# A change to a kernel

A Trainium2 kernel in raw Bass. Each change is traced through the code before it is run; then its result is given, and at the end why.

## The inputs

From the reference program:

~~~python
D_MODEL = 1024
BATCH = 1
SEQ = 256
DEPTH = 1
DEC_BATCH = 8
DEC_SEQ = 8
PAST_LEN = 1024
PAGE_SIZE = 128
H_A = 4
DK_A = 64
DV_A = 2 * DK_A
ROPE_THETA = 10000.0
Q_BLOCK = 128
H_M = 4
DH_M = 128
CONV_W = 4
M_CHUNK = 64
N_EXP = 32
TOP_K = 4
D_FF = D_MODEL
SWIGLU_LIMIT = 7.0
SWIGLU_ALPHA = 1.702
MOE_BLOCK = 128
EPS = 1e-6
W_QA = H_A * 2 * DK_A
W_VA = H_A * DV_A
W_M = H_M * DH_M
SPLIT_SIZES = (W_QA, W_QA, W_VA, W_M, W_M, W_M, W_M, 2 * H_M, D_MODEL, D_MODEL)
D_IN = sum(SPLIT_SIZES)
SPLIT_POINTS = tuple(sum(SPLIT_SIZES[: i + 1]) for i in range(len(SPLIT_SIZES) - 1))
kernel_name = "hybrid_diffattn_mlstm_moe_adaln_step"
F32 = jnp.float32
~~~

The reference program's inputs, by name, type and shape:

~~~text
x_prompt: float32 [1, 256, 1024]
x_sample: float32 [8, 8, 1024]
c_prompt: float32 [1, 1024]
c_sample: float32 [8, 1024]
cache_k: float32 [1, 80, 128, 4, 2, 64]
cache_v: float32 [1, 80, 128, 4, 128]
state_conv: float32 [1, 8, 3, 1024]
state_C: float32 [1, 8, 4, 128, 128]
state_n: float32 [1, 8, 4, 128]
state_m: float32 [1, 8, 4]
page_table: int32 [8, 8]
w_ada: float32 [1, 1024, 6144]
b_ada: float32 [1, 6144]
g_norm1: float32 [1, 1024]
g_norm2: float32 [1, 1024]
w_in: float32 [1, 1024, 5640]
b_gates: float32 [1, 8]
lambda_q1: float32 [1, 64]
lambda_k1: float32 [1, 64]
lambda_q2: float32 [1, 64]
lambda_k2: float32 [1, 64]
g_subln: float32 [1, 128]
w_conv: float32 [1, 4, 1024]
b_conv: float32 [1, 1024]
g_mnorm: float32 [1, 4, 128]
w_up_a: float32 [1, 512, 1024]
w_up_b: float32 [1, 512, 1024]
w_out: float32 [1, 1024, 1024]
w_router: float32 [1, 1024, 32]
b_router: float32 [1, 32]
w_gu: float32 [1, 32, 1024, 2048]
b_gu: float32 [1, 32, 2048]
w_down: float32 [1, 32, 1024, 1024]
b_down: float32 [1, 32, 1024]
g_final: float32 [1024]
~~~

## The kernel

This version passes the check below. Parts that the changes do not touch are left out, as marked.

~~~python
from contextlib import ExitStack
import concourse.bass as bass
import numpy as np
from concourse import mybir
F32 = mybir.dt.float32
BF16 = mybir.dt.bfloat16
I32 = mybir.dt.int32
U32 = mybir.dt.uint32
ALU = mybir.AluOpType
ACT = mybir.ActivationFunctionType
AX = mybir.AxisListType.X
P = 128
D = 1024
KT = D // P
TP = 256
NB, TD = 8, 8
TS = NB * TD
NT = TP + TS
TILES = [(0, 128), (128, 128), (256, 64)]
H = 4
DK = 64
PAGES, PAGE = 8, 128
N_POOL = 80
NE = 32
TOPK = 4
FF = 1024
EPS = 1e-6
LAM_INIT = 0.8 - 0.6
LIMIT, ALPHA = 7.0, 1.702
BIG = -1e30
# ... lines 31 to 42 stand in the diff
    cols, at, n = [], {}, 0
    def put(name, a):
        nonlocal n
        full = np.zeros((P, a.shape[1]), np.float32)
        full[:a.shape[0]] = a
        at[name] = (n, a.shape[1])
        cols.append(full)
        n += a.shape[1]
    i = np.arange(P)
    le = (i[:, None] <= i[None, :]).astype(np.float32)
    s = np.arange(TS)
    blk = ((s[:, None] // TD == s[None, :] // TD) & (s[:, None] <= s[None, :])).astype(np.float32)
    blk128 = np.zeros((P, TS), np.float32)
# ... lines 56 to 68 stand in the diff
    put("attmask", np.concatenate([np.zeros((P, P)), np.where(i[None, :] <= i[:, None], 0, BIG)],
                                  1).astype(np.float32))
    r = np.arange(P)
# ... lines 72 to 75 left out
    pos = np.concatenate([np.arange(TP), PAGES * PAGE + np.arange(TS) % TD]).astype(np.float32)
# ... lines 77 to 80 left out
        for j, (t0, m) in enumerate(TILES):
# ... lines 82 to 84 left out
    sel = np.zeros((H, H, P), np.float32)
    for h in range(H):
        sel[h, h] = 1
    put("hsel", sel.reshape(H, -1))
    start = np.zeros(NT, bool)
# ... lines 90 to 97 stand in the diff
            return ctx.enter_context(nc.sbuf_tensor(name, shape, dt))
        def sem(name):
            return ctx.enter_context(nc.semaphore(name))
        ring = sb("ring", [P, RING, UNIT])
        xT = sb("xT", [P, KT, NT])
        hT = sb("hT", [P, KT, NT])
        keep = sb("keep", [P, n_keep])
        vecT = sb("vecT", [P, 128])
        bias_hot = sb("bias_hot", [P, SLOTS], BF16)
# ... lines 107 to 114 left out
        ints = sb("ints", [1, N_INTS], I32)
        psum = ctx.enter_context(nc.psum_tensor("psum", [P, 8, 512], F32))
        def const(name, rows=P):
# ... lines 118 to 123 stand in the diff
                self.at = start
            def take(self, *shape):
                m = int(np.prod(shape))
                v = region[:, self.at:self.at + m]
                self.at += m
                assert self.at <= REGION, self.at
                if len(shape) == 2:
                    v = v.rearrange("p (a b) -> p a b", a=shape[0])
                if len(shape) == 3:
# ... lines 133 to 139 stand in the diff
        kT = A.take(H, NT)
        q_rot = A.take(2, 512)
        k_rot = A.take(3, 512)
# ... lines 143 to 199 left out
        E = Area(0)
        h2_tok = E.take(3, D)
        accT = E.take(KT, NT)
# ... lines 203 to 224 stand in the diff
        top8 = E.take(3, 8)
        idxf = E.take(3, 8)
        ew = E.take(3, 4)
        esum = E.take(3)
        b_rt = E.take(NE)
        w_rt = E.take(KT, NE)
# ... lines 231 to 243 stand in the diff
        V_ADA, V_G1, V_G2, V_GF, V_WC, V_BC, V_GS, V_GM = 0, 48, 56, 64, 72, 104, 112, 113
        LAM, NLAM, COEF, GS = small[:, 0:4], small[:, 4:5], small[:, 5:6], small[:, 6:7]
        MX, LS, RC = small[:, 8:12], small[:, 12:16], small[:, 16:20]
# ... lines 247 to 251 left out
        unit_landed = [sem(f"unit_landed{i}") for i in range(RING)]
# ... lines 253 to 256 left out
        vec_in = sem("vec_in")
        table_in = sem("table_in")
        mrows_in = sem("mrows_in")
        moe_in = sem("moe_in")
# ... lines 261 to 316 left out
        unit_read = [sem(f"unit_read{i}") for i in range(RING)]
        gate_clamped = sem("gate_clamped")
        gate_sig = sem("gate_sig")
        gs_ready = sem("gs_ready")
        up_clamped = sem("up_clamped")
        act_ready = sem("act_ready")
        act_turned = sem("act_turned")
        actT_copied = sem("actT_copied")
        bias_hot_ready = sem("bias_hot_ready")
        sel_ready = sem("sel_ready")
        gathered = sem("gathered")
        hg_copied = sem("hg_copied")
        hg_turned = sem("hg_turned")
        hgT_copied = sem("hgT_copied")
        selw_ready = sem("selw_ready")
        selw_turned = sem("selw_turned")
        selwT_copied = sem("selwT_copied")
        y_copied = sem("y_copied")
        combined = sem("combined")
        added = sem("added")
# ... lines 337 to 352 left out
        def bank(*key):
            return psum[:, groups[key][0], :]
# ... lines 355 to 388 left out
        moe_slot = [(first_slot + i) % RING for i in range(RING)]
        landed_base = [count[moe_slot[i]] for i in range(RING)]
# ... lines 391 to 413 left out
        def load_pages(engine, name):
            cache = I["cache_k" if name[0] == "K" else "cache_v"]
            dst = unit(name, PAGES)
            for g in range(PAGES):
                at = PAGES * name[1] + g
                page = engine.value_load(ints[0:1, at:at + 1], min_val=0, max_val=N_POOL - 1)
# ... lines 420 to 427 stand in the diff
            def mm(out, lhsT, rhs, start, stop):
                return pe.matmul(out, lhsT, rhs, start=start, stop=stop, skip_group_check=True)
            ident = const("ident")
            ones = const("causal")[:, P:2 * P]
# ... lines 432 to 479 left out
            pe.wait_ge(vec_in, 16 * 9)
            out = claim(pe, ALLB, "vec")
            pe.transpose(out[:, 0:117], vec_rows[0:117, :], ident[0:117, 0:117]).then_inc(full_sem("vec"), 1)
# ... lines 483 to 496 left out
            def turn_heads(name, j):
                t0, n = TILES[j]
                pe.wait_ge(rotated, (0 if name == "q" else 3) + j + 1)
                out = claim(pe, HIGH, name + "T", j)
                src = q_rot[:, j % 2, :] if name == "q" else k_rot[:, j, :]
# ... lines 502 to 615 left out
            for h in range(H):
                out = claim(pe, LOW, "oss", h)
                mm(out[:, 0:NT], ones, o_sq[:, h, :], True, True).then_inc(full_sem("oss", h), 1)
# ... lines 619 to 650 left out
            pe.transpose(out[:, 192:224], n_rows[0:32, :], ident[0:32, 0:32]).then_inc(full_sem("cs"), 1)
# ... lines 652 to 679 left out
            for h in range(H):
# ... lines 681 to 725 left out
                mm(out[:, TP:NT], ones, qe[:, 1, :], False, True).then_inc(full_sem("den", h), 1)
# ... lines 727 to 730 left out
                mm(out[:, 0:NT], ones, hsq, True, True).then_inc(full_sem("hss", h), 1)
            pe.wait_ge(c_ready, H)
            out = claim(pe, ALLB, "n_out")
            pe.transpose(out[0:36, 0:P], nT, ident).then_inc(full_sem("n_out"), 1)
# ... lines 735 to 741 left out
            for m in range(KT):
# ... lines 743 to 749 left out
                else:
                    pe.wait_ge(x1_squared, m)
                    mm(ss2[:, 0:NT], ones, x1_sq[:, m - 1, :], m == 1, False)
            last_use[("wo0", 0)] = last_use[("wo1", 0)] = full("wo", KT - 1)
            pe.wait_ge(x1_squared, KT)
# ... lines 755 to 761 stand in the diff
                    last = mm(out[NE * g:NE * g + NE, 0:NT], w_rt[:, 4 * i + g, :], hT[:, 4 * i + g, :],
                              i == 0, i == 1)
# ... lines 764 to 778 left out
            before = const("before")
# ... lines 780 to 785 left out
            last.then_inc(full_sem("pos"), 1)
# ... lines 787 to 799 left out
            upto = const("causal", NE)[:, 0:NE]
            mm(out[0:NE, 0:1], upto, plan[0:NE, 0:1], True, True)
            mm(out[0:1, NE:2 * NE], plan[0:NE, 0:1], upto, True, True).then_inc(full_sem("cum"), 1)
# ... lines 803 to 916 stand in the diff
                for j, (t0, n) in enumerate(TILES):
                    out = claim(pe, ALLB, "y", j, half)
                    for i in range(4):
                        last = pe.transpose(out[0:n, P * i:P * i + P], xT[:, 4 * half + i, t0:t0 + n], ident)
# ... lines 921 to 925 left out
        def over(ap, axis, n):
            v = ap.unsqueeze(axis)
            shape = list(v.shape)
# ... lines 929 to 931 left out
        def _(dve):
            steps = [0, dve_step]
            def step(ins):
                steps[0] += 1
                ins.then_inc(steps[1], 1)
                dve.wait_ge(steps[1], steps[0])
            iota, valid = const("iota"), const("valid")
            step(dve.memset(M0[:, 0:1], 0.0))
            norms = [0]
            def mean_square(out, src, n, *key):
                dve.tensor_scalar(out, src, 1.0 / n, EPS, ALU.mult, ALU.add).then_inc(free_sem(*key), 1)
# ... lines 943 to 976 left out
            def modulate(which, g_col, shift_m, scale_m, done):
# ... lines 978 to 987 left out
                dve.tensor_tensor(samples, samples, over(shift[:, :, 1:9], 3, TD), ALU.add)\
                    .then_inc(done, 1)
                dve.wait_ge(*own(done))
# ... lines 991 to 996 left out
            dve.wait_ge(vec_in, 16 * 9)
# ... lines 998 to 1015 left out
            for w in "qk":
                for j, (t0, n) in enumerate(TILES):
# ... lines 1018 to 1028 left out
                    dst = (q_rot[0:n, j % 2, :] if w == "q" else k_rot[0:n, j, :])\
# ... lines 1030 to 1037 left out
            for h in range(H):
                for c in range(2):
                    rows = slice(DK * c, DK * c + DK)
# ... lines 1041 to 1330 left out
            for rows in (3 * NE, 2 * NE, NE):
                step(dve.tensor_copy(gu_bias[0:rows, :], bias_f32[0:rows, :]))
                if rows > NE:
                    rest = bias_f32[0:rows - NE, :]
# ... lines 1335 to 1340 left out
            step(dve.memset(wT, 0.0))
            dve.wait_ge(*full("ss2"))
            mean_square(rstd[:], bank("ss2")[:, 0:NT], D, "ss2")
# ... lines 1344 to 1350 stand in the diff
            dve.tensor_tensor(logits[0:TS, 2, :], lg[0:TS, 2, :], b_rt[0:TS, :], ALU.add)\
                .then_inc(free_sem("logit"), 1)
            dve.wait_ge(*drained("logit"))
# ... lines 1354 to 1372 left out
            dve.wait_ge(*full("pos"))
# ... lines 1374 to 1379 left out
            rounds = pos.rearrange("p j (r e) -> p j r e", r=ROUNDS)
# ... lines 1381 to 1383 left out
            dve.tensor_tensor(plan[0:NE, 2:1 + ROUNDS], pp[0:NE, 128:129].to_broadcast([NE, ROUNDS - 1]),
                              const("rounds", NE), ALU.is_gt).then_inc(free_sem("pos"), 1)
            dve.wait_ge(*drained("pos"))
            step(dve.tensor_reduce(plan[0:NE, 1:2], plan[0:NE, 2:1 + ROUNDS], AX, ALU.add))
            dve.tensor_scalar(plan[0:NE, 0:1], plan[0:NE, 1:2], 1.0, None, ALU.add).then_inc(blocks_ready, 1)
            dve.wait_ge(*own(blocks_ready))
            dve.wait_ge(*full("cum"))
            step(dve.tensor_copy(plan[0:NE, 1:2], bank("cum")[0:NE, 0:1]))
            step(dve.tensor_scalar(ints[0:1, AT_LATER:AT_LATER + 1], bank("cum")[0:1, 2 * NE - 1:2 * NE], -1.0,
                                   None, ALU.add))
# ... lines 1394 to 1409 stand in the diff
            def slots(column):
                for j in range(3):
                    last = dve.tensor_scalar(sel[:, j, :], lanes[:, 0:SLOTS], pos[:, j, column], None,
                                             ALU.is_equal)
                last.then_inc(sel_ready, 1)
            def slot_weights(column, expert):
                for j in range(3):
                    last = dve.tensor_scalar(selw[:, j, :], lanes, pos[:, j, column], wts[:, j, expert],
                                             ALU.is_equal, ALU.mult)
                last.then_inc(selw_ready, 1)
            def hot(expert):
                dve.tensor_copy(bias_hot[0:3 * NE, :],
                                const("expert_hot", 3 * NE)[:, expert].to_broadcast([3 * NE, SLOTS]))\
                    .then_inc(bias_hot_ready, 1)
            hot(slice(0, 1))
            slots(slice(0, 1))
            dve.tensor_copy(plan_row[0:1, 0:1], plan_row[0:1, 1:2]).then_inc(tables, 1)
# ... lines 1427 to 1469 stand in the diff
            later = dve.value_load(ints[0:1, AT_LATER:AT_LATER + 1], min_val=NE - 1, max_val=MAX_BLOCKS - 1)
            with dve.Fori(0, later) as p:
                b = p + 1
                column, next_column = [dve.value_load(ints[0:1, bass.ds(b + at, 1)], min_val=0,
                                                      max_val=ROUNDS * NE - 1)
                                       for at in (AT_COLUMN, AT_COLUMN + 1)]
                expert = dve.value_load(ints[0:1, bass.ds(b + AT_EXPERT, 1)], min_val=0, max_val=NE - 1)
# ... lines 1477 to 1486 stand in the diff
            for half in range(2):
# ... lines 1488 to 1494 stand in the diff
                dve.tensor_tensor(x_s, x_s, add.rearrange("p m b t -> p m (b t)"), ALU.add)
                for i in range(4):
                    m = 4 * half + i
                    last = dve.scalar_tensor_tensor(xT[:, m, 0:TP], accT[:, m, 0:TP], gate[:, i, 0:1],
# ... lines 1499 to 1509 left out
            for j, (t0, n) in enumerate(TILES):
                for half in range(2):
                    cols = slice(512 * half, 512 * half + 512)
# ... lines 1513 to 1517 left out
        def _(act):
            def copy(out, src):
                return act.activation(out, src, ACT.Copy)
# ... lines 1521 to 1528 left out
            for j, (t0, n) in enumerate(TILES):
                for half in range(2):
                    act.wait_ge(*full("xT", j, half))
                    src = bank("xT", j, half).rearrange("p (k t) -> p k t", k=4)[:, :, 0:n]
                    copy(xT[:, 4 * half:4 * half + 4, t0:t0 + n], src).then_inc(free_sem("xT", j, half), 1)
# ... lines 1534 to 1544 left out
            def heads_T(name, j):
                t0, n = TILES[j]
                act.wait_ge(*full(name + "T", j))
                src = bank(name + "T", j).rearrange("p (h t) -> p h t", h=H)[:, :, 0:n]
                copy((qT if name == "q" else kT)[:, :, t0:t0 + n], src).then_inc(free_sem(name + "T", j), 1)
# ... lines 1550 to 1552 left out
            for j, (t0, n) in enumerate(TILES):
                act.wait_ge(*full("v", j))
                copy(va[0:n, j, :], bank("v", j)[0:n, :]).then_inc(free_sem("v", j), 1)
# ... lines 1556 to 1567 left out
            def att_output(i):
                h, qb = items[i]
                act.wait_ge(*full("PV", i))
                copy(oT[:, h, P * qb:P * qb + P], bank("PV", i)[:, 0:P]).then_inc(free_sem("PV", i), 1)
                act.wait_ge(*drained("PV", i))
            exps(0)
            for i, (h, qb) in enumerate(items):
# ... lines 1575 to 1580 left out
                copy(aT[:, i % 2, 0:n], bank("aT", i)[:, 0:n]).then_inc(free_sem("aT", i), 1)
# ... lines 1582 to 1584 left out
                if i % 2:
# ... lines 1586 to 1589 left out
                    copy(hmT[:, m, :], bank("om", m)[:, 0:NT]).then_inc(free_sem("om", m), 1)
# ... lines 1591 to 1618 left out
            for b in range(NB):
# ... lines 1620 to 1626 left out
                copy(pTn[0:TS, :], bank("pTn", b)[0:TS, 0:P]).then_inc(free_sem("pTn", b), 1)
# ... lines 1628 to 1635 left out
            def copy_ada(i):
# ... lines 1637 to 1639 left out
                copy(ada_rows[i], bank("ada", i)).then_inc(free_sem("ada", i), 1)
# ... lines 1641 to 1670 left out
            for j, (t0, n) in enumerate(TILES):
                act.wait_ge(*full("vm", j))
                copy(vm[0:n, j, :], bank("vm", j)[0:n, :]).then_inc(free_sem("vm", j), 1)
# ... lines 1674 to 1690 left out
            for h in range(H):
# ... lines 1692 to 1694 left out
                copy(bcS, bank("bc1", h)[:, 0:384]).then_inc(free_sem("bc1", h), 1)
# ... lines 1696 to 1710 left out
            copy(n_rows[0:36, :], bank("n_out")[0:36, 0:P]).then_inc(free_sem("n_out"), 1)
# ... lines 1712 to 1720 left out
            for m in range(KT):
                act.wait_ge(*drained("wo", m))
                act.activation(x1_sq[:, m, :], xT[:, m, :], ACT.Square).then_inc(x1_squared, 1)
# ... lines 1724 to 1726 left out
            copy(part_logits, bank("part_logits")[:, 0:NT]).then_inc(free_sem("part_logits"), 1)
# ... lines 1728 to 1737 left out
            for m in range(KT):
                act.wait_ge(*full("bd", m))
                copy(accT[:, m, :], bank("bd", m)[:, 0:NT]).then_inc(free_sem("bd", m), 1)
                act.wait_ge(*drained("bd", m))
            def copy_gathered(b, first):
# ... lines 1743 to 1786 stand in the diff
        def _(pool):
            c2 = I["c_sample"]
            pool.dma_start(c_rows[0:1, :], I["c_prompt"]).then_inc(c_in, 16)
            pool.dma_start(c_rows[1:9, :], c2).then_inc(c_in, 16)
            row = 0
            for name, n in (("b_ada", 48), ("g_norm1", 8), ("g_norm2", 8), ("g_final", 8), ("w_conv", 32),
                            ("b_conv", 8), ("g_subln", 1), ("g_mnorm", 4)):
# ... lines 1794 to 1800 stand in the diff
                pool.dma_start(small[0:H, 21:29], I["state_m"].rearrange("b h -> h b")).then_inc(table_in, 16)
                pool.dma_start(small[0:H, 29:30], I["b_gates"].rearrange("o h -> h o")[0:H])\
                    .then_inc(table_in, 16)
                pool.dma_start(small[0:H, 30:31], I["b_gates"].rearrange("o h -> h o")[H:2 * H])\
                    .then_inc(table_in, 16)
            for w, tile_, name in (("k", k_rot, "k"), ("v", va, "v")):
                for j, (t0, n) in enumerate(TILES):
# ... lines 1808 to 1811 left out
                    dst = O[name + "_prompt"][t0:t0 + n, :] if j < 2 else O[name + "_sample"]
                    pool.dma_start(dst, tile_[0:n, j, :]).then_inc(k_stored, 16)
# ... lines 1814 to 1820 left out
            pool.dma_start(cs_rows[0:24, :], I["state_conv"]).then_inc(mrows_in, 16)
            pool.dma_start(n_rows[0:32, :], I["state_n"]).then_inc(mrows_in, 16)
# ... lines 1823 to 1827 left out
            pool.dma_start(O["conv_prompt"], tail_rows[0:3, :]).then_inc(tail_out, 16)
            pool.dma_start(O["conv_sample"], tail_rows[3:27, :]).then_inc(tail_out, 16)
            pool.wait_ge(m_rows, 1)
            with nc.allow_non_contiguous_dma(reason="a few words"):
                pool.dma_start(O["m_prompt"], rows_t[0:H, TP - 1:TP]).then_inc(state_out, 16)
# ... lines 1833 to 1835 left out
            pool.dma_start(O["C_prompt"].rearrange("h d e -> d h e"), C_p).then_inc(state_out, 16)
# ... lines 1837 to 1839 left out
            pool.dma_start(O["n_prompt"], n_rows[0:4, :]).then_inc(state_out, 16)
            pool.dma_start(O["n_sample"], n_rows[4:36, :]).then_inc(state_out, 16)
            pool.wait_ge(state_out, 96)
# ... lines 1843 to 1848 stand in the diff
            pool.dma_start(bd_rows[0:NE, :], I["b_down"]).then_inc(moe_in, 16)
            pool.dma_start(fin_gain, I["g_final"].to_broadcast([P, D])).then_inc(gain_in, 16)
            for j, (t0, n) in enumerate(TILES):
                for half in range(2):
                    pool.wait_ge(*drained("y", j, half))
                dst = O["y_prompt"][t0:t0 + n, :] if j < 2 else O["y_sample"]
                pool.dma_start(dst, y_out[0:n, j, :]).then_inc(y_stored, 16)
            pool.wait_ge(y_stored, 48)
        @block.sync
        def _(sp):
            sp.dma_start(ints[0:1, 0:64], I["page_table"]).then_inc(page_in, 16)
            sp.dma_start(keep[:], I["const"][:, 0:n_keep]).then_inc(const_in, 16)
# ... lines 1861 to 1863 left out
            sp.dma_start(x_tok[0:TS, 2, :], I["x_sample"]).then_inc(x_in, 16)
            sp.wait_ge(page_in, 16)
            for i, (name, n_dma) in enumerate(units):
                if i == 0:
                    sp.wait_ge(c_in, 32)
                if i == 4:
                    sp.wait_ge(vec_in, 16 * 9)
# ... lines 1871 to 1879 left out
                s = slot_of[name]
                if name[0] == "K":
                    load_pages(sp, name)
# ... lines 1883 to 1900 stand in the diff
            with sp.Fori(1, NE) as e:
                before = sp.value_load(ints[0:1, bass.ds(e + (AT_BLOCKS - 1), 1)], min_val=1,
                                       max_val=MAX_BLOCKS)
                expert_weights(bass.ds(e, 1), before)
# ... lines 1905 to 1923 left out
}
def kernel(**inputs):
# ... lines 1926 to 1932 stand in the diff
        a = np.ascontiguousarray(inputs[name]).reshape(shape)
        arrays["in_" + name] = a
# ... lines 1935 to 1940 stand in the diff
~~~

## The check

Each version is built for the chip and then run in the instruction-level simulator with its race detector on. The run must end, and the outputs must be finite and agree with the reference within bounds. A version can fail by a data race, a semaphore race, a deadlock, NaN or inf, wrong values, a read of memory that it has not written, or a refusal by the build. The simulator fills memory that was never written with NaN and refuses most reads of bytes that still belong to an earlier tile.

## Change 1, to the kernel above

~~~diff
--- before.py
+++ after.py
@@ -31,12 +31,15 @@
 RING = 6
 REGION = 18120
 UNIT = 4096
-SLOTS = 64
+SLOTS = 32
+GROUPS = P // SLOTS
+WIDE = FF // GROUPS
 ROUNDS = -(-NT // SLOTS)
 MAX_BLOCKS = NE + NT * TOPK // SLOTS
 AT_EXPERT = 64
-AT_COLUMN = AT_EXPERT + MAX_BLOCKS + 1
-AT_BLOCKS = AT_COLUMN + MAX_BLOCKS + 1
+N_LIST = MAX_BLOCKS + 1
+AT_COLUMN = AT_EXPERT + N_LIST
+AT_BLOCKS = AT_COLUMN + N_LIST
 AT_LATER = AT_BLOCKS + NE
 N_INTS = AT_LATER + 1
 def const_pack():
@@ -56,13 +59,9 @@
     blk128[:TS] = blk
     put("ident", np.eye(P, dtype=np.float32))
     put("causal", np.concatenate([le, np.ones((P, P), np.float32), le, blk128], 1))
-    put("before", (i[:, None] < i[None, :]).astype(np.float32))
     put("iota", np.tile(i.astype(np.float32), (P, 1)))
     put("valid", np.stack([np.ones(P), np.ones(P), i < TS], 1).astype(np.float32))
     put("blkind", (s[:, None] // TD == np.arange(NB)[None, :]).astype(np.float32))
-    put("slots", np.tile(i % SLOTS, (P, 1)).astype(np.float32))
-    put("round_start", np.tile(np.repeat(-1.0 - SLOTS * np.arange(ROUNDS), NE), (P, 1)).astype(np.float32))
-    put("rounds", np.tile(np.arange(1, ROUNDS) * SLOTS + 0.5, (P, 1)).astype(np.float32))
     put("expert_hot", np.concatenate([np.tile(np.eye(NE), (4, 1)), np.zeros((4 * NE, 1))],
                                      1).astype(np.float32))
     keep = n
@@ -90,8 +89,13 @@
     start[[0] + [TP + TD * b for b in range(NB)]] = True
     put("carry", np.tile(np.where(start, 0, 1).astype(np.float32), (H, 1)))
     put("drop", np.tile(np.where(start, BIG, 0).astype(np.float32), (H, 1)))
-    return np.concatenate(cols, 1), at, keep
-def build(nc, I, O, const_at, n_const, n_keep):
+    late = n
+    put("before", (i[:, None] < i[None, :]).astype(np.float32))
+    put("slots", np.tile(i % SLOTS, (P, 1)).astype(np.float32))
+    put("round_start", np.tile(np.repeat(-1.0 - SLOTS * np.arange(ROUNDS), NE), (P, 1)).astype(np.float32))
+    put("rounds", np.tile(np.arange(1, ROUNDS) * SLOTS + 0.5, (P, 1)).astype(np.float32))
+    return np.concatenate(cols, 1), at, keep, late
+def build(nc, I, O, const_at, n_const, n_keep, n_late):
     ctx = ExitStack()
     with ctx:
         def sb(name, shape, dt=F32):
@@ -118,6 +122,8 @@
             a, m = const_at[name]
             if a + m <= n_keep:
                 return keep[0:rows, a:a + m]
+            if a >= n_late:
+                return late_const[0:rows, a - n_late:a - n_late + m]
             return front_const[0:rows, a - n_keep:a - n_keep + m]
         class Area:
             def __init__(self, start):
@@ -133,7 +139,7 @@
                     v = v.rearrange("p (a b c) -> p a b c", a=shape[0], b=shape[1])
                 return v
         front_area = Area(0)
-        front_const = front_area.take(n_const - n_keep)
+        front_const = front_area.take(n_late - n_keep)
         A = Area(front_area.at)
         va = A.take(3, 512)
         qT = A.take(H, NT)
@@ -203,22 +209,24 @@
         fin_at = E.at
         fin_sq = Area(fin_at).take(KT, NT)
         bias_f32 = Area(E.at + KT * NT).take(2 * FF)
-        act_g = E.take(512)
-        act_s = E.take(512)
-        act_u = E.take(512)
-        hg_rows = E.take(512)
-        y_rows = E.take(512)
-        actT = E.take(4, P)
-        hgT = E.take(4, P)
+        act_g = E.take(WIDE)
+        act_s = E.take(WIDE)
+        act_u = E.take(WIDE)
+        hg_rows = E.take(WIDE)
+        y_rows = E.take(WIDE)
+        actT = E.take(2, P)
+        hgT = E.take(2, P)
+        fin_junk = E.take(512)
+        fin_add = E.take(512)
         sel = E.take(3, SLOTS)
         selw = E.take(3, P)
         selwT = E.take(NT)
         E.at = max(E.at, fin_at + KT * NT + 2 * FF)
+        late_const = E.take(n_const - n_late)
         logits = E.take(3, NE)
         mask = E.take(3, NE)
         wts = E.take(3, NE)
         eq = E.take(3, NE)
-        pos = E.take(3, ROUNDS * NE)
         part_logits = E.take(NT)
         hot4 = E.take(3, TOPK, NE)
         hot4w = E.take(3, TOPK, NE)
@@ -231,13 +239,14 @@
         wT = E.take(NT)
         bd_rows = E.take(D)
         plan = E.take(2 + ROUNDS)
-        begun = E.take(MAX_BLOCKS + 1)
-        plan_row = E.take(MAX_BLOCKS + 1)
+        begun = E.take(N_LIST)
+        plan_row = E.take(N_LIST)
         fin_ss = E.take(6)
         fin_rstd = E.take(3)
         fin_gain = E.take(D)
         x1_sq = Area(REGION - KT * NT).take(KT, NT)
         assert E.at <= REGION - KT * NT
+        pos = E.take(3, ROUNDS * NE)
         y_out = h2_tok
         top_ix = sb("top_ix", [P, 3, 8], U32)
         gu_bias = oT[:].rearrange("p h t -> p (h t)").bitcast(BF16)[0:3 * NE, 0:2 * FF]
@@ -420,8 +429,7 @@
                 engine.dma_start(dst[:, g, :], cache[bass.ds(page, 1), :, :].rearrange("o p c -> p (o c)"))\
                     .then_inc(landed(name)[0], 16)
         KEY_PAGES = {"act": (0, 1, 5, 7), "dve": (2, 3, 4, 6)}
-        B_GATE, B_UP, B_Y, B_HG, B_ACT_T, B_SEL_T, B_HG_T = 0, 1, 2, 3, 4, 5, 6
-        B_SUM = (6, 4)
+        B_GATE, B_UP, B_Y, B_HG, B_SUM = 0, 1, 2, 3, 4
         block = ctx.enter_context(nc.Block())
         @block.tensor
         def _(pe):
@@ -755,7 +763,7 @@
             mm(ss2[:, 0:NT], ones, x1_sq[:, KT - 1, :], False, True).then_inc(full_sem("ss2"), 1)
             pe.wait_ge(h2_ready, 1)
             pe.wait_ge(h_shifted, 2 * KT)
-            pe.wait_ge(moe_in, 48)
+            pe.wait_ge(moe_in, 64)
             out = claim(pe, ALLB, "part_logits")
             for i in range(2):
                 for g in range(4):
@@ -803,114 +811,118 @@
             down_bias(range(2, 4))
             pe.wait_ge(begun_ready, 1)
             out = claim(pe, ALLB, "list")
-            mm(out[0:1, 0:MAX_BLOCKS + 1], ones[0:NE, 0:1], begun[0:NE, :], True, True)
-            mm(out[0:1, 64:64 + MAX_BLOCKS + 1], plan[0:NE, 0:1], begun[0:NE, :], True, True)\
+            mm(out[0:1, 0:N_LIST], ones[0:NE, 0:1], begun[0:NE, :], True, True)
+            mm(out[0:1, P:P + N_LIST], plan[0:NE, 0:1], begun[0:NE, :], True, True)\
                 .then_inc(full_sem("list"), 1)
             down_bias(range(4, KT))
-            H0, H1 = slice(0, SLOTS), slice(SLOTS, P)
-            def pair(out_bank, lhsT, rhs_at, start, stop):
-                for h, rows in enumerate((H0, H1)):
-                    last = mm(psum[rows, out_bank, :], lhsT, rhs_at(h), start, stop)
+            LANES = [slice(SLOTS * c, SLOTS * c + SLOTS) for c in range(GROUPS)]
+            def spread(out_bank, lhsT, rhs_at, start, stop):
+                for c in range(GROUPS):
+                    last = mm(psum[LANES[c], out_bank, 0:WIDE], lhsT, rhs_at(slice(WIDE * c, WIDE * c + WIDE)),
+                              start, stop)
                 return last
             def gather(b):
                 for j, (t0, m) in enumerate(TILES):
-                    last = pair(B_HG, sel[0:m, j, :],
-                                lambda h: h2_tok[0:m, j, 512 * h:512 * h + 512], j == 0, j == 2)
+                    last = spread(B_HG, sel[0:m, j, :], lambda cols: h2_tok[0:m, j, cols], j == 0, j == 2)
                 last.then_inc(gathered, 1)
             def turn_gathered():
-                for i in range(4):
-                    last = pe.transpose(psum[:, B_HG_T, P * i:P * i + P], hg_rows[:, P * i:P * i + P], ident)
+                rows = hg_rows.rearrange("q (p j) -> q j p", j=2)
+                for j in range(2):
+                    last = pe.transpose(psum[:, B_HG, P * j:P * j + P], rows[:, j, :], ident)
                 last.then_inc(hg_turned, 1)
-            def column_products(bank_, u, halves, lhsT_at, first, last_k, done):
-                for k in range(4):
-                    last = pair(bank_, lhsT_at(k), lambda h: u[:, k, halves(h)], first and k == 0,
-                                last_k and k == 3)
-                last.then_inc(done, 1)
-            def gate_or_up(b, expert, q, bank_, between):
-                pair(bank_, bias_hot[0:3 * NE, :],
-                     lambda h: gu_bias[:, FF * q + 512 * h:FF * q + 512 * h + 512], True, False)
-                for half in range(2):
-                    i = 2 * q + half
-                    if half == 1:
-                        between()
-                    pe.wait_ge(unit_landed[moe_slot[i]], 16 * expert + (landed_base[i] + 16))
-                    u = ring[:, moe_slot[i], :].rearrange("p (k f) -> p k f", k=4)
-                    column_products(bank_, u, lambda h: slice(512 * h, 512 * h + 512),
-                                    lambda k: hgT[:, k, SLOTS * half:SLOTS * half + SLOTS],
-                                    False, half == 1, unit_read[i])
-            def combine(i):
-                for h, rows in enumerate((H0, H1)):
-                    last = mm(psum[:, B_SUM[i % 2] + h, 0:NT], y_rows[rows, P * i:P * i + P],
-                              selwT[rows, :], True, True)
-                last.then_inc(combined, 1)
-            def expert_block(b, expert, first):
-                if not first:
-                    pe.wait_ge(gate_clamped, b)
-                pe.wait_ge(bias_hot_ready, b + 1)
-                pe.wait_ge(hgT_copied, b + 1)
-                gate_or_up(b, expert, 0, B_GATE, lambda: None)
-                if not first:
-                    pe.wait_ge(y_copied, b)
-                    pe.wait_ge(selwT_copied, b)
-                    pe.wait_ge(hgT_copied, b + 1)
-                    combine(0)
-                    pe.wait_ge(actT_copied, b)
-                    combine(1)
-                    pe.wait_ge(up_clamped, b)
-                def rest():
-                    if not first:
-                        pe.wait_ge(added, 4 * b - 3)
-                        combine(2)
-                        pe.wait_ge(added, 4 * b - 2)
-                        combine(3)
-                gate_or_up(b, expert, 1, B_UP, rest)
-                pe.wait_ge(sel_ready, b + 2)
-                pe.wait_ge(hg_copied, b + 1)
-                gather(b + 1)
-                if not first:
-                    pe.wait_ge(added, 4 * b)
-                pe.wait_ge(act_ready, b + 1)
-                for i in range(4):
-                    last = pe.transpose(psum[:, B_ACT_T, P * i:P * i + P], act_u[:, P * i:P * i + P], ident)
+            def bias_rows():
+                for q, out_bank in ((0, B_GATE), (1, B_UP)):
+                    spread(out_bank, bias_hot[0:3 * NE, :],
+                           lambda cols: gu_bias[:, FF * q + cols.start:FF * q + cols.stop], True, False)
+            def gate_up_quarter(c, expert):
+                pe.wait_ge(unit_landed[moe_slot[c]], 16 * expert + (landed_base[c] + 16))
+                u = ring[:, moe_slot[c], :].rearrange("p (j f) -> p j f", j=2)
+                for j in range(2):
+                    for q, out_bank in ((0, B_GATE), (1, B_UP)):
+                        last = spread(out_bank, hgT[:, j, LANES[c]],
+                                      lambda cols: u[:, j, FF * q + cols.start:FF * q + cols.stop],
+                                      False, c == 3 and j == 1)
+                last.then_inc(unit_read[c], 1)
+            def turn_act():
+                rows = act_u.rearrange("q (p j) -> q j p", j=2)
+                for j in range(2):
+                    last = pe.transpose(psum[:, B_Y, P * j:P * j + P], rows[:, j, :], ident)
                 last.then_inc(act_turned, 1)
-                pe.wait_ge(hg_copied, b + 2)
-                turn_gathered()
-                pe.wait_ge(selw_ready, b + 1)
-                for j, (t0, m) in enumerate(TILES):
-                    last = pe.transpose(psum[:, B_SEL_T, t0:t0 + m], selw[0:m, j, :], ident[0:m, 0:m])
-                last.then_inc(selw_turned, 1)
-                pe.wait_ge(actT_copied, b + 1)
-                if not first:
-                    pe.wait_ge(y_copied, b)
+            def down(expert):
                 for half in range(2):
                     i = 4 + half
                     pe.wait_ge(unit_landed[moe_slot[i]], 16 * expert + (landed_base[i] + 16))
-                    u = ring[:, moe_slot[i], :].rearrange("p (k f) -> p k f", k=4)
-                    column_products(B_Y, u, lambda h: slice(512 * h, 512 * h + 512),
-                                    lambda k: actT[:, k, SLOTS * half:SLOTS * half + SLOTS],
-                                    half == 0, half == 1, unit_read[i])
+                    u = ring[:, moe_slot[i], :].rearrange("p (c j f) -> p c j f", c=2, j=2)
+                    for c in range(2):
+                        for j in range(2):
+                            last = spread(B_Y, actT[:, j, LANES[2 * half + c]], lambda cols: u[:, c, j, cols],
+                                          half == 0 and c == 0 and j == 0, half == 1 and c == 1 and j == 1)
+                    last.then_inc(unit_read[i], 1)
+            def combine(r):
+                for c in range(GROUPS):
+                    last = mm(psum[:, B_SUM + c, 0:NT], y_rows[LANES[c], P * r:P * r + P],
+                              selwT[LANES[c], :], True, True)
+                last.then_inc(combined, 1)
+            def turn_weights():
+                for j, (t0, m) in enumerate(TILES):
+                    last = pe.transpose(psum[:, B_Y, t0:t0 + m], selw[0:m, j, :], ident[0:m, 0:m])
+                last.then_inc(selw_turned, 1)
+            def expert_block(b, expert, before_expert, first):
+                pe.wait_ge(hgT_copied, b + 1)
+                pe.wait_ge(bias_hot_ready, b + 1)
+                if not first:
+                    pe.wait_ge(gate_clamped, b)
+                    pe.wait_ge(up_clamped, b)
+                bias_rows()
+                gate_up_quarter(0, expert)
+                if not first:
+                    pe.wait_ge(act_ready, b)
+                    pe.wait_ge(selwT_copied, b)
+                    turn_act()
+                gate_up_quarter(1, expert)
+                if not first:
+                    pe.wait_ge(actT_copied, b)
+                    down(before_expert)
+                pe.wait_ge(sel_ready, b + 2)
+                gather(b + 1)
+                gate_up_quarter(2, expert)
+                if not first:
+                    pe.wait_ge(y_copied, b)
+                    pe.wait_ge(added, 2 * b - 1)
+                    combine(0)
+                gate_up_quarter(3, expert)
+                pe.wait_ge(hg_copied, b + 2)
+                turn_gathered()
+                if not first:
+                    pe.wait_ge(added, 2 * b)
+                    combine(1)
+                pe.wait_ge(selw_ready, b + 1)
+                turn_weights()
             for b in range(8):
                 pe.wait_ge(bank_free[b], used[b])
             pe.wait_ge(sel_ready, 1)
             gather(0)
             pe.wait_ge(hg_copied, 1)
             turn_gathered()
-            expert_block(0, 0, True)
+            expert_block(0, 0, 0, True)
             pe.wait_ge(tables, 1)
             later = pe.value_load(ints[0:1, AT_LATER:AT_LATER + 1], min_val=NE - 1, max_val=MAX_BLOCKS - 1)
             with pe.Fori(0, later) as p:
                 b = p + 1
-                expert = pe.value_load(ints[0:1, bass.ds(b + AT_EXPERT, 1)], min_val=0, max_val=NE - 1)
-                expert_block(b, expert, False)
+                expert, before_expert = [pe.value_load(ints[0:1, bass.ds(p + at, 1)], min_val=0, max_val=NE - 1)
+                                         for at in (AT_EXPERT + 1, AT_EXPERT)]
+                expert_block(b, expert, before_expert, False)
             blocks = later + 1
+            pe.wait_ge(act_ready, blocks)
+            pe.wait_ge(selwT_copied, blocks)
+            turn_act()
+            pe.wait_ge(actT_copied, blocks)
+            down(NE - 1)
             pe.wait_ge(y_copied, blocks)
-            pe.wait_ge(selwT_copied, blocks)
             pe.wait_ge(hgT_copied, blocks + 1)
-            pe.wait_ge(actT_copied, blocks)
-            for i in range(4):
-                if i >= 2:
-                    pe.wait_ge(added, 4 * blocks + (i - 5))
-                combine(i)
+            for r in range(2):
+                pe.wait_ge(added, 2 * blocks + (r - 1))
+                combine(r)
             pe.wait_ge(acc_final, 1)
             for half in range(2):
                 pe.wait_ge(x2_ready, half + 1)
@@ -1344,7 +1356,7 @@
             rsqrt(rstd[:])
             modulate(1, V_G2, 24, 32, h2_ready)
             step(dve.memset(logits, 0.0))
-            dve.wait_ge(moe_in, 48)
+            dve.wait_ge(moe_in, 64)
             dve.wait_ge(*full("logit"))
             lg = bank("logit")[:, 0:96].rearrange("p (j e) -> p j e", j=3)
             step(dve.tensor_tensor(logits[:, 0:2, :], lg[:, 0:2, :], over(b_rt, 1, 2), ALU.add))
@@ -1394,16 +1406,16 @@
             dve.tensor_copy(ints[0:1, AT_BLOCKS:AT_BLOCKS + NE], bank("cum")[0:1, NE:2 * NE])\
                 .then_inc(free_sem("cum"), 1)
             dve.wait_ge(*drained("cum"))
-            dve.tensor_scalar(begun[0:NE, :], iota[0:NE, 0:MAX_BLOCKS + 1], plan[0:NE, 1:2], None,
+            dve.tensor_scalar(begun[0:NE, :], iota[0:NE, 0:N_LIST], plan[0:NE, 1:2], None,
                               ALU.is_ge).then_inc(begun_ready, 1)
             dve.wait_ge(*own(begun_ready))
             dve.wait_ge(*full("list"))
             ls = bank("list")
-            step(dve.tensor_copy(ints[0:1, AT_EXPERT:AT_EXPERT + MAX_BLOCKS + 1], ls[0:1, 0:MAX_BLOCKS + 1]))
-            step(dve.tensor_tensor(plan_row[0:1, :], iota[0:1, 0:MAX_BLOCKS + 1],
-                                   ls[0:1, 64:64 + MAX_BLOCKS + 1], ALU.subtract))
-            dve.scalar_tensor_tensor(ints[0:1, AT_COLUMN:AT_COLUMN + MAX_BLOCKS + 1], plan_row[0:1, :],
-                                     float(NE), ls[0:1, 0:MAX_BLOCKS + 1], ALU.mult, ALU.add)\
+            step(dve.tensor_copy(ints[0:1, AT_EXPERT:AT_EXPERT + N_LIST], ls[0:1, 0:N_LIST]))
+            step(dve.tensor_tensor(plan_row[0:1, :], iota[0:1, 0:N_LIST],
+                                   ls[0:1, P:P + N_LIST], ALU.subtract))
+            dve.scalar_tensor_tensor(ints[0:1, AT_COLUMN:AT_COLUMN + N_LIST], plan_row[0:1, :],
+                                     float(NE), ls[0:1, 0:N_LIST], ALU.mult, ALU.add)\
                 .then_inc(free_sem("list"), 1)
             dve.wait_ge(*drained("list"))
             lanes = const("slots")
@@ -1427,43 +1439,35 @@
             dve.wait_ge(*own(tables))
             for m in range(KT):
                 dve.wait_ge(*drained("bd", m))
-            def add_sums(last_blocks, i):
-                dve.wait_ge(combined, 4 * last_blocks + (i - 3))
-                acc = accT.rearrange("p (h i) t -> p i h t", h=2)[:, i]
-                dve.tensor_tensor(acc, acc, psum[:, B_SUM[i % 2]:B_SUM[i % 2] + 2, 0:NT], ALU.add)\
+            acc_pairs = accT.rearrange("p (c r) t -> p r c t", r=2)
+            def add_sums(b, r):
+                dve.wait_ge(combined, 2 * b + (r + 1))
+                dve.tensor_tensor(acc_pairs[:, r], acc_pairs[:, r], psum[:, B_SUM:B_SUM + GROUPS, 0:NT], ALU.add)\
                     .then_inc(added, 1)
             def expert_block(b, column, expert, next_column, next_expert, first):
-                dve.wait_ge(unit_read[1], b + 1)
                 if not first:
-                    dve.wait_ge(gs_ready, b)
-                dve.tensor_scalar(act_g, psum[:, B_GATE, :], LIMIT, None, ALU.min).then_inc(gate_clamped, 1)
-                if not first:
-                    add_sums(b, 0)
-                    add_sums(b, 1)
-                dve.wait_ge(gate_sig, b + 1)
-                dve.wait_ge(gate_clamped, b + 1)
-                if not first:
-                    dve.wait_ge(act_ready, b)
-                dve.tensor_tensor(act_g, act_g, act_s, ALU.mult).then_inc(gs_ready, 1)
-                if not first:
-                    add_sums(b, 2)
-                    add_sums(b, 3)
+                    dve.wait_ge(selw_turned, b)
+                slot_weights(column, expert)
                 dve.wait_ge(gathered, b + 1)
                 slots(next_column)
                 if not first:
-                    dve.wait_ge(selw_turned, b)
-                slot_weights(column, expert)
+                    add_sums(b - 1, 0)
                 dve.wait_ge(unit_read[3], b + 1)
                 if not first:
+                    dve.wait_ge(act_ready, b)
                     dve.wait_ge(act_turned, b)
-                dve.tensor_scalar(act_u, psum[:, B_UP, :], LIMIT, -LIMIT, ALU.min, ALU.max)\
+                dve.tensor_scalar(act_g, psum[:, B_GATE, 0:WIDE], LIMIT, None, ALU.min).then_inc(gate_clamped, 1)
+                dve.tensor_scalar(act_u, psum[:, B_UP, 0:WIDE], LIMIT, -LIMIT, ALU.min, ALU.max)\
                     .then_inc(up_clamped, 1)
+                hot(next_expert)
+                dve.wait_ge(gate_sig, b + 1)
+                dve.wait_ge(gate_clamped, b + 1)
+                dve.tensor_tensor(act_g, act_g, act_s, ALU.mult).then_inc(gs_ready, 1)
                 dve.wait_ge(up_clamped, b + 1)
                 dve.wait_ge(gs_ready, b + 1)
                 dve.scalar_tensor_tensor(act_u, act_u, 1.0, act_g, ALU.add, ALU.mult).then_inc(act_ready, 1)
-                hot(next_expert)
                 if not first:
-                    dve.wait_ge(added, 4 * b)
+                    add_sums(b - 1, 1)
             expert_block(0, slice(0, 1), slice(0, 1), bass.ds(dve.value_load(
                 ints[0:1, AT_COLUMN + 1:AT_COLUMN + 2], min_val=0, max_val=ROUNDS * NE - 1), 1),
                 bass.ds(dve.value_load(ints[0:1, AT_EXPERT + 1:AT_EXPERT + 2], min_val=0, max_val=NE), 1), True)
@@ -1477,10 +1481,9 @@
                 next_expert = dve.value_load(ints[0:1, bass.ds(b + (AT_EXPERT + 1), 1)], min_val=0, max_val=NE)
                 expert_block(b, bass.ds(column, 1), bass.ds(expert, 1), bass.ds(next_column, 1),
                              bass.ds(next_expert, 1), False)
-            blocks = later + 1
-            for i in range(4):
-                add_sums(blocks, i)
-            dve.wait_ge(added, 4 * blocks)
+            for r in range(2):
+                add_sums(later, r)
+            dve.wait_ge(added, 2 * later + 2)
             steps[0], steps[1] = 0, tail_step
             dve.tensor_copy(plan_row[0:1, 0:1], plan_row[0:1, 1:2]).then_inc(acc_final, 1)
             dve.wait_ge(*own(acc_final))
@@ -1488,7 +1491,7 @@
                 ms = slice(4 * half, 4 * half + 4)
                 gate = modT[:, 40 + 4 * half:44 + 4 * half, :]
                 at = slice(4 * half, 4 * half + 4)
-                add = act_g[:, 256 * half:256 * half + 256].rearrange("p (m b t) -> p m b t", m=4, b=NB)
+                add = fin_add[:, 256 * half:256 * half + 256].rearrange("p (m b t) -> p m b t", m=4, b=NB)
                 step(dve.tensor_tensor(add, accT[:, at, TP:NT].rearrange("p m (b t) -> p m b t", b=NB),
                                        over(gate[:, :, 1:9], 3, TD), ALU.mult))
                 x_s = xT[:, ms, TP:NT]
@@ -1743,44 +1746,50 @@
                 act.wait_ge(gathered, b + 1)
                 if not first:
                     act.wait_ge(hg_turned, b)
-                copy(hg_rows, psum[:, B_HG, :]).then_inc(hg_copied, 1)
+                copy(hg_rows, psum[:, B_HG, 0:WIDE]).then_inc(hg_copied, 1)
             def copy_turned_gathered(b, first):
                 act.wait_ge(hg_turned, b + 1)
                 if not first:
                     act.wait_ge(unit_read[3], b)
-                copy(hgT, psum[:, B_HG_T, :].rearrange("p (k s) -> p k s", k=4)).then_inc(hgT_copied, 1)
+                copy(hgT, psum[:, B_HG, 0:WIDE].rearrange("p (j s) -> p j s", j=2)).then_inc(hgT_copied, 1)
+            def copy_act_and_rows(b, second):
+                act.wait_ge(act_turned, b + 1)
+                if not second:
+                    act.wait_ge(unit_read[5], b)
+                copy(actT, psum[:, B_Y, 0:WIDE].rearrange("p (j s) -> p j s", j=2)).then_inc(actT_copied, 1)
+                act.wait_ge(unit_read[5], b + 1)
+                if not second:
+                    act.wait_ge(combined, 2 * b)
+                copy(y_rows, psum[:, B_Y, 0:WIDE]).then_inc(y_copied, 1)
             def expert_block(b, first):
+                copy_gathered(b + 1, False)
+                copy_turned_gathered(b + 1, False)
                 act.wait_ge(gate_clamped, b + 1)
                 if not first:
                     act.wait_ge(gs_ready, b)
                 act.activation(act_s, act_g, ACT.Sigmoid, scale=ALPHA).then_inc(gate_sig, 1)
-                copy_gathered(b + 1, False)
-                act.wait_ge(act_turned, b + 1)
-                if not first:
-                    act.wait_ge(unit_read[5], b)
-                copy(actT, psum[:, B_ACT_T, :].rearrange("p (k s) -> p k s", k=4)).then_inc(actT_copied, 1)
-                copy_turned_gathered(b + 1, False)
                 act.wait_ge(selw_turned, b + 1)
                 if not first:
-                    act.wait_ge(combined, 4 * b)
-                copy(selwT, psum[:, B_SEL_T, 0:NT]).then_inc(selwT_copied, 1)
-                act.wait_ge(unit_read[5], b + 1)
-                copy(y_rows, psum[:, B_Y, :]).then_inc(y_copied, 1)
+                    act.wait_ge(combined, 2 * b)
+                copy(selwT, psum[:, B_Y, 0:NT]).then_inc(selwT_copied, 1)
             copy_gathered(0, True)
             copy_turned_gathered(0, True)
             expert_block(0, True)
             act.wait_ge(tables, 1)
             later = act.value_load(ints[0:1, AT_LATER:AT_LATER + 1], min_val=NE - 1, max_val=MAX_BLOCKS - 1)
-            with act.Fori(0, later) as p:
+            copy_act_and_rows(0, True)
+            expert_block(1, False)
+            with act.Fori(1, later) as p:
+                copy_act_and_rows(p, False)
                 expert_block(p + 1, False)
+            copy_act_and_rows(later, False)
             act.wait_ge(fin_ss_set, 1)
-            act.wait_ge(hgT_copied, later + 2)
             for half in range(2):
                 for j, (t0, n) in enumerate(TILES):
                     act.wait_ge(*full("y", j, half))
                     if half or j:
                         act.wait_ge(x2_squared, 3 * half + j)
-                    act.activation(hg_rows[0:n, :], bank("y", j, half)[0:n, :], ACT.Square,
+                    act.activation(fin_junk[0:n, :], bank("y", j, half)[0:n, :], ACT.Square,
                                    accum_out=fin_ss[0:n, 2 * j + half:2 * j + half + 1]).then_inc(x2_squared, 1)
             root(fin_rstd)
         @block.gpsimd
@@ -1794,7 +1803,7 @@
                 src = I[name].rearrange("a b -> (a b)").rearrange("(r c) -> r c", c=P)
                 pool.dma_start(vec_rows[row:row + n, :], src).then_inc(vec_in, 16)
                 row += n
-            pool.dma_start(front_const, I["const"][:, n_keep:n_const]).then_inc(vec_in, 16)
+            pool.dma_start(front_const, I["const"][:, n_keep:n_late]).then_inc(vec_in, 16)
             for i, name in enumerate(("lambda_q1", "lambda_k1", "lambda_q2", "lambda_k2")):
                 pool.dma_start(lam_rows[:, i, :], I[name].to_broadcast([P, DK])).then_inc(table_in, 16)
             with nc.allow_non_contiguous_dma(reason="a few words"):
@@ -1843,6 +1852,7 @@
             pool.wait_ge(hm_ready, 1)
             for part in range(3):
                 pool.dma_start(bias_f32[NE * part:NE * part + NE, :], I["b_gu"]).then_inc(bias_in, 16)
+            pool.dma_start(late_const, I["const"][:, n_late:n_const]).then_inc(moe_in, 16)
             pool.dma_start(w_rt, I["w_router"].rearrange("(k p) e -> p k e", p=P)).then_inc(moe_in, 16)
             pool.dma_start(b_rt, I["b_router"].to_broadcast([P, NE])).then_inc(moe_in, 16)
             pool.wait_ge(bd_cleared, 1)
@@ -1883,18 +1893,20 @@
                 else:
                     src, a = unit_source(name)
                     sp.dma_start(unit(name, a), src).then_inc(unit_landed[s], 16)
-            gu = I["w_gu"].rearrange("e (k p) f -> e p k f", p=P)
-            dn = I["w_down"].rearrange("e (k p) f -> e p k f", p=P)
+            gu = I["w_gu"].rearrange("e (c p j) f -> e c p (j f)", c=4, j=2)
+            dn = I["w_down"].rearrange("e (h c p j) f -> e h p c (j f)", h=2, c=2, j=2)
             def expert_weights(expert, blocks_before):
                 for i in range(RING):
                     if blocks_before is None:
                         sp.wait_ge(*last_use[units[len(units) - RING + i][0]])
                     else:
                         sp.wait_ge(unit_read[i], blocks_before)
-                    q, half = i // 2, i % 2
-                    w, f = (gu, FF * q) if q < 2 else (dn, 0)
-                    src = w[expert, :, 4 * half:4 * half + 4, f:f + FF].rearrange("o p k f -> p (o k) f")
-                    dst = ring[:, moe_slot[i], :].rearrange("p (k f) -> p k f", k=4)
+                    if i < 4:
+                        src = gu[expert, i].rearrange("o p f -> p (o f)")
+                        dst = ring[:, moe_slot[i], :]
+                    else:
+                        src = dn[expert, i - 4].rearrange("o p c f -> p (o c) f")
+                        dst = ring[:, moe_slot[i], :].rearrange("p (c f) -> p c f", c=2)
                     sp.dma_start(dst, src).then_inc(unit_landed[moe_slot[i]], 16)
             expert_weights(slice(0, 1), None)
             sp.wait_ge(tables, 1)
@@ -1926,7 +1938,7 @@
     import concourse.bacc as _bacc
     from concourse.bass_utils import run_bass_kernel_spmd as _run
     nc = _bacc.Bacc("TRN2", target_bir_lowering=False, num_devices=1)
-    pack, const_at, n_keep = const_pack()
+    pack, const_at, n_keep, n_late = const_pack()
     arrays = {"in_const": pack}
     I = {"const": nc.dram_tensor("in_const", pack.shape, F32, kind="ExternalInput").ap()}
     for name, shape in _INS.items():
@@ -1935,6 +1947,6 @@
         I[name] = nc.dram_tensor("in_" + name, shape, mybir.dt.from_np(a.dtype), kind="ExternalInput").ap()
     O = {name: nc.dram_tensor("out_" + name, shape, F32, kind="ExternalOutput").ap()
          for name, shape, _ in _OUTS}
-    build(nc, I, O, const_at, pack.shape[1], n_keep)
+    build(nc, I, O, const_at, pack.shape[1], n_keep, n_late)
     r = _run(nc, [arrays], core_ids=[0])
     return tuple(r.results[0]["out_" + name].reshape(final) for name, _, final in _OUTS)
~~~

### Trace

1. Hunks in order.
 - Constants: SLOTS 32, GROUPS 4, WIDE 256, ROUNDS 10, MAX_BLOCKS 72, N_LIST 73, AT_COLUMN 137, AT_BLOCKS 210, AT_LATER 242, N_INTS 243.
 - Const pack: `before`, `slots`, `round_start`, `rounds` move behind `late`. `const()` gains a `late_const` branch, and `front_const` ends at `n_late`.
 - Area E: `act_*`, `hg_rows`, `y_rows` become 256 wide, `actT`/`hgT` become (2, P). `fin_junk`, `fin_add`, `late_const` are new, and `pos` moves behind the assert.
 - Banks: gate 0, up 1, Y 2, HG 3, SUM 4 to 7.
 - PE: `moe_in` 64, list second half at column P, a new block pipeline with `down` and `combine` one block late, and new tail.
 - DVE: `moe_in` 64, N_LIST, new `add_sums` and block order, `fin_add`.
 - ACT: `copy_act_and_rows`, loop from 1, `fin_junk`.
 - Pool: two constant DMAs. SP: new weight layouts.
 - `kernel()`: `n_late` is passed through.

2. Space in E. `h2_tok` and `accT` end at 5632. Five 256s give 6912, `actT`+`hgT` 7424, `fin_junk`+`fin_add` 8448, `sel` 8544, `selw` 8928, `selwT` 9248. The max with 5632+2560+2048 gives 10240. `late_const` takes 128+128+320+9 = 585, to 10825. Then 384 → 11209, `part_logits` 11529, the hots 12297, top8 to esum 12360, router 12648, `wT` 12968, `bd_rows` 13992, `plan` 14004, two lists 14150, fin_ss/fin_rstd 14159, `fin_gain` 15183. The limit of the assert is 18120-2560 = 15560, so it holds. `pos` then spans 15183 to 16143, inside REGION.

3. Does `pos` on top of `x1_sq` race? The last reader of `x1_sq` is the `ss2` matmul. The DVE runs `dve.wait_ge(*full("ss2"))` well before `dve.wait_ge(*full("pos"))`, so that overlap is ordered.

4. Is `late_const` written before its readers? `pool.dma_start(late_const, ...).then_inc(moe_in, 16)` makes four DMAs on `moe_in`, counting `bd_rows`. PE and DVE both wait for 64, the full total, before `before`, `slots` or `rounds`. The older tenants of columns 10240 to 10825 stand in left-out lines, so nothing is claimed about them.

5. Lists. `iota` has 128 columns and 73 are used. The list bank holds 0:73 and 128:201, disjoint. The largest `b` is 71, so `AT_EXPERT + 1 + 71` = 136 and `AT_COLUMN + 1 + 71` = 209, both last entries of their lists. `plan` has 12 columns and `2:1+ROUNDS` is 2:11.

6. Shapes of the block. `gather` gives hg_rows[32c+s, f] = h2[s, 256c+f]. `"q (p j) -> q j p"` turns that into hgT[p, j, 32c+s] = h2[s, 256c+2p+j]. The source `"e (c p j) f -> e c p (j f)"` has row 256c+2p+j, which matches. For `down`, rows 512h+256c+2p+j meet `LANES[2 * half + c]`, which matches too. Each `spread` writes one 32-partition quadrant per c. Its first product in each quadrant has start True, and the Trainium skill's PSUM page makes a start clear the bits of the bank in the quadrants written only, so the four groups do not disturb each other.

7. `combine(r)`: K = 32 row tiles c go to banks 4+c, so different row tiles never share a bank. Row 128r+p of group c is y column 256c+128r+p, tile m = 2c+r, as `"p (c r) t -> p r c t"` reads it. The DVE add has one PSUM operand, which is allowed.

8. Block 0, by hand.
 - PE: gather(0), turn, `hgT_copied` ≥ 1, `bias_hot_ready` ≥ 1, bias rows, quarters 0 and 1, `sel_ready` ≥ 2, gather(1).
 - DVE: slot_weights (`selw_ready` 1), `gathered` ≥ 1, slots (`sel_ready` 2). It next waits for `unit_read[3]` ≥ 1.
 - PE: quarters 2 and 3, `hg_copied` ≥ 2, turn, `selw_ready` ≥ 1, turn_weights into bank 2.
 - DVE and ACT: clamps, sigmoid, `act_ready` 1, `selwT_copied` 1.
 Everything moves. `added` is 0, since every `add_sums` in the DVE block stands under `if not first`.

9. Block 1 up to the down product. `gate_clamped` ≥ 1 and `up_clamped` ≥ 1 are met. Quarter 0, `act_ready` ≥ 1, `selwT_copied` ≥ 1, turn_act into bank 2. ACT copies `actT`, PE quarter 1, down(0), and `unit_read[5]` reaches 1. ACT copies `y_rows` (`y_copied` 1). DVE has passed `selw_turned` ≥ 1 and, with gather(1) done, `gathered` ≥ 2, so `sel_ready` is 3. PE does gather(2) and quarter 2.

10. Can the SP queue stall this? For expert 1 it waits unit_read[i] ≥ blocks before. Units 0 to 3 come free without the down of their own block; unit 4 is released by the down in the next block, which needs only quarters 0 and 1 already requested. No cycle there.

11. The first combine. PE executes `pe.wait_ge(y_copied, b)`, met, then `pe.wait_ge(added, 2 * b - 1)`, that is `added` ≥ 1, and only afterwards `combine(0)`. DVE in the same block calls `add_sums(b - 1, 0)`, whose first line is `dve.wait_ge(combined, 2 * b + (r + 1))` with b = 0, r = 0: `combined` ≥ 1. Only `combine` increments `combined`, and only `add_sums` increments `added` in the printed lines. PE waits for the add of a product that it has not issued.

12. Could a left-out line give `added` an initial one? The earlier version waited `added` ≥ 4b-3 before combine(2), which reuses the banks of combine(0). At b = 1 that is 1, the first add exactly. With a hidden initial increment that wait would have passed before the DVE read those banks, a race in a version that passes. The printed final wait `2 * later + 2` also equals the number of adds with nothing extra. So `added` starts at 0.

13. Later places have the same offset. In block b, the adds done before combine(0) number 2(b-1), against a wait for 2b-1. combine(1) waits for 2b while 2b-1 are possible. For a middle b = 20 it is 38 against 39. In the tail `2 * blocks + (r - 1)` asks 2·blocks-1 when 2·blocks-2 exist. Nothing rescues the first trip, since `later` is at least 31.

14. Weighing. Data layout, bank use, and the late constants give no printed fault before this point; one unseen matter is the former use of the `late_const` columns. The wait cycle in block 1 is certain on every schedule: PE held on `added` ≥ 1, DVE on `combined` ≥ 1, then ACT and SP behind them. The forecast is a hang in the first trip of the expert loop.

Verdict before the run: it deadlocks (chance of passing: 3 in 100).

### Result

The version deadlocked.

~~~text
DeadlockException: Deadlock detected!
simulate(): machine quiescent with 41 timeline(s) still parked — deadlock:
  core 0 I-2583: parked on SemWait { wait: SyncWait { sync_type: semaphore, id: 212, ant_name: Some("added"), wait_mode: sem_ge_reg, wait_value: None, wait_reg: Some("PE_tmp_2580") }, receive_overhead_ns: 29 }
  core 0 I-4265: parked on SemWait { wait: SyncWait { sync_type: semaphore, id: 211, ant_name: Some("combined"), wait_mode: sem_ge_reg, wait_value: None, wait_reg: Some("DVE_tmp_4262") }, receive_overhead_ns: 7 }
  core 0 I-5046: parked on SemWait { wait: SyncWait { sync_type: semaphore, id: 205, ant_name: Some("hg_turned"), wait_mode: sem_ge_imm, wait_value: Some(3), wait_reg: None }, receive_overhead_ns: 4 }
[cut]
~~~

## Trying a fix

Steps 11 and 13 found this: `PE_tmp_2580` is the PE wait on `added` before `combine(0)`, `DVE_tmp_4262` the DVE wait on `combined`. Both waits in the block and the tail's ask one add too many; `hg_turned` ≥ 3 only shows ACT held behind PE.

~~~diff
--- before.py
+++ after.py
@@ -889,5 +889,5 @@
                 if not first:
                     pe.wait_ge(y_copied, b)
-                    pe.wait_ge(added, 2 * b - 1)
+                    pe.wait_ge(added, 2 * b - 2)
                     combine(0)
                 gate_up_quarter(3, expert)
@@ -895,5 +895,5 @@
                 turn_gathered()
                 if not first:
-                    pe.wait_ge(added, 2 * b)
+                    pe.wait_ge(added, 2 * b - 1)
                     combine(1)
                 pe.wait_ge(selw_ready, b + 1)
@@ -922,5 +922,5 @@
             pe.wait_ge(hgT_copied, blocks + 1)
             for r in range(2):
-                pe.wait_ge(added, 2 * blocks + (r - 1))
+                pe.wait_ge(added, 2 * blocks + (r - 2))
                 combine(r)
             pe.wait_ge(acc_final, 1)
~~~

Before `combine(r)` in block b exactly 2(b-1)+r adds exist, now the count awaited, so each reuse of banks 4 to 7 still follows the add that reads them. At b = 1 the first wait is for zero. These waits also order the DVE's successive adds to `accT`. The main remaining risk is a hidden fault in the former tenants of the `late_const` and `pos` columns, which the hang may have masked. Chance of passing: 80 in 100.

The patched version passed the check.

The run confirms that the three lowered counts remove the deadlock and that the check then passes; the patched version was not run on a chip. The patch cures the fault and keeps the change whole. Before `combine(0)`, the count `2 * b - 2` is one that `pe.wait_ge(sel_ready, b + 2)` already implies, since the DVE issues `slots` in block b after the adds of its block b-1. The three hunks ran together, so none is proven alone. The printed lines show no further place to mend.

## Why change 1 failed

The deciding rule comes from the code: a wait must not stand, in its own engine's order, ahead of the instruction without which the increment it needs cannot come. Before the change, `combine(0)` and `combine(1)` were issued before any wait on `added` in the block, and `4 * b - 3` asked only for the add of a product already issued.

A chip would hang as well, since the Trainium skill's page on debugging hangs lists unsatisfiable semaphore waits as a cause (not run).

The trace in hindsight. The forecast of a hang in the first trip was right. Steps 11 and 13 decided it and hold, and the patched version changes the places they name. Step 12 argued, without seeing every line, that `added` gets no initial increment, and the parked wait supports it. Step 4 left the earlier users of the `late_const` columns open. The patched version does not touch them and passed, which settles that doubt for the check only.

To carry over. When a pipelined loop moves the consumer one block behind and halves the steps per block, count for each wait on a "buffer free" semaphore how many increments can exist before the product it guards, starting with the first trip and ending with the tail.
